# Start of the kernel: token-major loads for the first RMS norm, activation-table placement, and the order of the S5 parameter work

A Trainium2 kernel in raw Bass, reviewed for correctness before it was run.

## The reference

~~~python
import math
import jax, jax.numpy as jnp
from jax import lax
import numpy as np
D_MODEL = 1024
BATCH = 1
SEQ = 1024
DEPTH = 1
HEAD_DIM = 64
D_MIX = D_MODEL
SSM_GROUP = 16
SSM_WIDTH = D_MIX // 4
SSM_GROUPS = SSM_WIDTH // SSM_GROUP
SSM_STATE = 64
DSA_HEADS = (D_MIX - SSM_WIDTH) // (2 * HEAD_DIM)
FOX_HEADS = DSA_HEADS
DSA_WIDTH = DSA_HEADS * HEAD_DIM
FOX_WIDTH = FOX_HEADS * HEAD_DIM
DSA_PATTERNS = ((128, 1), (512, 4), (2048, 16))
DSA_BLOCK = 128
FOX_BLOCK = 128
D_FF = ((8 * D_MODEL // 3 + 255) // 256) * 256
IN_SIZES = (SSM_WIDTH, 3 * DSA_WIDTH, 3 * FOX_WIDTH, FOX_HEADS)
N_IN = sum(IN_SIZES)
RMS_EPS = 1e-6
kernel_name = 'hybrid_s5_dilated_fox_block'
def rms_norm(x, g):
    xf = x.astype(jnp.float32)
    y = xf * lax.rsqrt(jnp.mean(xf * xf, axis=-1, keepdims=True) + RMS_EPS)
    return (y * g.astype(jnp.float32)).astype(x.dtype)
def _complex_affine_combine(e1, e2):
    a1r, a1i, b1r, b1i = e1
    a2r, a2i, b2r, b2i = e2
    ar = a2r * a1r - a2i * a1i
    ai = a2r * a1i + a2i * a1r
    br = a2r * b1r - a2i * b1i + b2r
    bi = a2r * b1i + a2i * b1r + b2i
    return (ar, ai, br, bi)
def s5_mixer(u, log_dt, a_re, a_im, b_re, b_im, c_re, c_im, d_skip, w_glu, b_glu):
    bsz, seq, _ = u.shape
    dtype = u.dtype
    f32 = jnp.float32
    dt = jnp.exp(log_dt.astype(f32))[:, None]
    ar, ai = a_re.astype(f32), a_im.astype(f32)
    decay = jnp.exp(ar * dt)
    abar_re = decay * jnp.cos(ai * dt)
    abar_im = decay * jnp.sin(ai * dt)
    mag2 = ar * ar + ai * ai
    coef_re = ((abar_re - 1.0) * ar + abar_im * ai) / mag2
    coef_im = (abar_im * ar - (abar_re - 1.0) * ai) / mag2
    br, bi = b_re.astype(f32), b_im.astype(f32)
    bbar_re = coef_re[..., None] * br - coef_im[..., None] * bi
    bbar_im = coef_re[..., None] * bi + coef_im[..., None] * br
    ug = u.reshape(bsz, seq, SSM_GROUPS, SSM_GROUP)
    x_re = jnp.einsum('bsgc,gpc->sbgp', ug, bbar_re.astype(dtype))
    x_im = jnp.einsum('bsgc,gpc->sbgp', ug, bbar_im.astype(dtype))
    shape = x_re.shape
    elems = (jnp.broadcast_to(abar_re.astype(dtype), shape),
             jnp.broadcast_to(abar_im.astype(dtype), shape), x_re, x_im)
    _, _, h_re, h_im = lax.associative_scan(_complex_affine_combine, elems, axis=0)
    y = (jnp.einsum('sbgp,gcp->bsgc', h_re, c_re)
         - jnp.einsum('sbgp,gcp->bsgc', h_im, c_im))
    y = y.reshape(bsz, seq, SSM_WIDTH) + d_skip * u
    g = jax.nn.gelu(y)
    return g * jax.nn.sigmoid(g @ w_glu + b_glu)
def dilated_window_branch(q, k, v, window, dilation):
    bsz, seq, nh, dh = q.shape
    span = window // dilation
    blk = DSA_BLOCK
    length = seq // dilation
    nb = -(-length // blk)
    lp = nb * blk
    def to_strided(t):
        t = t.reshape(bsz, length, dilation, nh, dh)
        return jnp.pad(t, ((0, 0), (0, lp - length), (0, 0), (0, 0), (0, 0)))
    def key_blocks(t):
        t = jnp.pad(to_strided(t), ((0, 0), (blk, 0), (0, 0), (0, 0), (0, 0)))
        t = t.reshape(bsz, nb + 1, blk, dilation, nh, dh)
        return jnp.concatenate([t[:, :-1], t[:, 1:]], axis=2)
    qs = to_strided(q).reshape(bsz, nb, blk, dilation, nh, dh)
    ks, vs = key_blocks(k), key_blocks(v)
    s = jnp.einsum('bnqrhd,bnkrhd->bnrhqk', qs, ks).astype(jnp.float32)
    qi = jnp.arange(blk)[:, None]
    ki = jnp.arange(2 * blk)[None, :]
    dist = blk + qi - ki
    key_row = (jnp.arange(nb) * blk - blk)[:, None, None] + ki[None]
    valid = (dist >= 0) & (dist <= span) & (key_row >= 0)
    s = jnp.where(valid[None, :, None, None], s, -jnp.inf)
    m = jnp.max(s, axis=-1, keepdims=True)
    p = jnp.exp(s - m)
    den = jnp.sum(p, axis=-1, keepdims=True)
    o = jnp.einsum('bnrhqk,bnkrhd->bnqrhd', (p / den).astype(v.dtype), vs)
    lse = (m + jnp.log(den))[..., 0]
    o = o.reshape(bsz, lp, dilation, nh, dh)[:, :length].reshape(bsz, seq, nh, dh)
    lse = lse.transpose(0, 1, 4, 2, 3).reshape(bsz, lp, dilation, nh)[:, :length]
    return o, lse.reshape(bsz, seq, nh)
def dilated_attention(q, k, v):
    results = [dilated_window_branch(q, k, v, w, d) for (w, d) in DSA_PATTERNS]
    outs = jnp.stack([r[0] for r in results], axis=0)
    lses = jnp.stack([r[1] for r in results], axis=0)
    wts = jax.nn.softmax(lses, axis=0).astype(q.dtype)
    return jnp.einsum('pbsh,pbshd->bshd', wts, outs)
def forgetting_attention(q, k, v, log_f):
    bsz, seq, nh, dh = q.shape
    cum = jnp.cumsum(log_f, axis=1).transpose(0, 2, 1)
    outs = []
    for i in range(seq // FOX_BLOCK):
        q0, q1 = i * FOX_BLOCK, (i + 1) * FOX_BLOCK
        s = jnp.einsum('bqhd,bkhd->bhqk', q[:, q0:q1], k[:, :q1]).astype(jnp.float32)
        bias = cum[:, :, q0:q1, None] - cum[:, :, None, :q1]
        causal = jnp.arange(q0, q1)[:, None] >= jnp.arange(q1)[None, :]
        p = jax.nn.softmax(jnp.where(causal, s + bias, -jnp.inf), axis=-1)
        outs.append(jnp.einsum('bhqk,bkhd->bqhd', p.astype(v.dtype), v[:, :q1]))
    return jnp.concatenate(outs, axis=1)
def setup_inputs(seed: int = 0) -> dict:
    key = jax.random.key(seed)
    ks = jax.random.split(key, 24)
    f32 = jnp.float32
    L, D, G, P, C = DEPTH, D_MODEL, SSM_GROUPS, SSM_STATE, SSM_GROUP
    def nrm(k, shape, scale):
        return jax.random.normal(k, shape, f32) * scale
    def gain(k, shape):
        return 1.0 + 0.02 * jax.random.normal(k, shape, f32)
    n_idx = jnp.arange(P, dtype=f32)
    return {
        'x': jax.random.normal(ks[0], (BATCH, SEQ, D), f32),
        'g_pre_mix': gain(ks[1], (L, D)),
        'w_in': nrm(ks[2], (L, D, N_IN), D ** -0.5),
        'b_f': 1.0 + 3.0 * jax.random.uniform(ks[3], (L, FOX_HEADS), f32),
        'ssm_log_dt': jax.random.uniform(ks[4], (L, G), f32, math.log(1e-3), math.log(1e-1)),
        'ssm_a_re': -0.5 + 0.01 * jax.random.normal(ks[5], (L, G, P), f32),
        'ssm_a_im': math.pi * n_idx + 0.01 * jax.random.normal(ks[6], (L, G, P), f32),
        'ssm_b_re': nrm(ks[7], (L, G, P, C), (2 * C) ** -0.5),
        'ssm_b_im': nrm(ks[8], (L, G, P, C), (2 * C) ** -0.5),
        'ssm_c_re': nrm(ks[9], (L, G, C, P), (2 * P) ** -0.5),
        'ssm_c_im': nrm(ks[10], (L, G, C, P), (2 * P) ** -0.5),
        'ssm_d': nrm(ks[11], (L, SSM_WIDTH), 1.0),
        'w_glu': nrm(ks[12], (L, SSM_WIDTH, SSM_WIDTH), SSM_WIDTH ** -0.5),
        'b_glu': nrm(ks[13], (L, SSM_WIDTH), 0.01),
        'g_mix': gain(ks[14], (L, D_MIX)),
        'w_out': nrm(ks[15], (L, D_MIX, D), D_MIX ** -0.5),
        'g_post_mix': gain(ks[16], (L, D)),
        'g_pre_ffn': gain(ks[17], (L, D)),
        'w_gate_up': nrm(ks[18], (L, D, 2 * D_FF), D ** -0.5),
        'w_down': nrm(ks[19], (L, D_FF, D), D_FF ** -0.5),
        'g_post_ffn': gain(ks[20], (L, D)),
    }
def reference(x, g_pre_mix, w_in, b_f, ssm_log_dt, ssm_a_re, ssm_a_im, ssm_b_re, ssm_b_im,
              ssm_c_re, ssm_c_im, ssm_d, w_glu, b_glu, g_mix, w_out, g_post_mix,
              g_pre_ffn, w_gate_up, w_down, g_post_ffn):
    bsz, seq, _ = x.shape
    scale = HEAD_DIM ** -0.5
    offsets = [int(o) for o in np.cumsum(IN_SIZES)[:-1]]
    for l in range(DEPTH):
        h = rms_norm(x, g_pre_mix[l])
        proj = h @ w_in[l]
        u_ssm, qkv_dsa, qkv_fox, f_logit = jnp.split(proj, offsets, axis=-1)
        y_ssm = s5_mixer(u_ssm, ssm_log_dt[l], ssm_a_re[l], ssm_a_im[l], ssm_b_re[l],
                         ssm_b_im[l], ssm_c_re[l], ssm_c_im[l], ssm_d[l], w_glu[l], b_glu[l])
        qkv_dsa = qkv_dsa.reshape(bsz, seq, 3, DSA_HEADS, HEAD_DIM)
        y_dsa = dilated_attention(qkv_dsa[:, :, 0] * scale, qkv_dsa[:, :, 1], qkv_dsa[:, :, 2])
        qkv_fox = qkv_fox.reshape(bsz, seq, 3, FOX_HEADS, HEAD_DIM)
        log_f = jax.nn.log_sigmoid((f_logit + b_f[l]).astype(jnp.float32))
        y_fox = forgetting_attention(qkv_fox[:, :, 0] * scale, qkv_fox[:, :, 1],
                                     qkv_fox[:, :, 2], log_f)
        gm = g_mix[l]
        mixed = jnp.concatenate([
            rms_norm(y_ssm, gm[:SSM_WIDTH]),
            rms_norm(y_dsa.reshape(bsz, seq, DSA_WIDTH), gm[SSM_WIDTH:SSM_WIDTH + DSA_WIDTH]),
            rms_norm(y_fox.reshape(bsz, seq, FOX_WIDTH), gm[SSM_WIDTH + DSA_WIDTH:]),
        ], axis=-1)
        x = x + rms_norm(mixed @ w_out[l], g_post_mix[l])
        h = rms_norm(x, g_pre_ffn[l])
        gate, up = jnp.split(h @ w_gate_up[l], 2, axis=-1)
        x = x + rms_norm((jax.nn.silu(gate) * up) @ w_down[l], g_post_ffn[l])
    return x
_drawn_inputs = setup_inputs
def setup_inputs(seed=0):
    import zlib
    import numpy as np
    out = dict(_drawn_inputs(seed))
    spreads = {}
    factors = {'ssm_a_re': 8.0,
     'ssm_b_re': 3.358,
     'ssm_b_im': 3.402,
     'ssm_c_re': 3.332,
     'ssm_c_im': 3.374,
     'b_glu': 8.0,
     'g_mix': 3.541,
     'g_post_mix': 3.493,
     'g_pre_ffn': 3.466,
     'g_post_ffn': 5.126}
    for name, (base, spread) in spreads.items():
        noise = np.random.default_rng([zlib.crc32(name.encode()), seed]).standard_normal(out[name].shape)
        drawn = base * np.exp(spread * noise) if base else spread * noise
        out[name] = __import__('jax').numpy.asarray(drawn.astype(out[name].dtype))
    for name, factor in factors.items():
        out[name] = (out[name] * factor).astype(out[name].dtype)
    return out
~~~

## The kernel before

This version passed the check below.

Parts that the change does not touch are left out, as marked.

~~~python
import math
from contextlib import ExitStack
import numpy as np
import concourse.bass as bass
from concourse import mybir
P = 128
D = 1024
SEQ = 1024
KT = D // P
NT = SEQ // P
HALF = 512
DH = 64
NH = 6
SSM_W = 256
G, CH, ST = 16, 16, 64
TS = 8
NC = SEQ // TS
NJ = G // 2
ATT_W = NH * DH
D_FF = 2816
FT = D_FF // P
PARTS = (2, 4, 4, 4, 4, 4)
NCONV = 3
NPAIR = FT - NCONV
OPERANDS = ("A11", "S2", "A12", "S3", "S1", "A22", "S4")
SUMS = ("S1", "S2", "S3", "S4")
VW = 256
VF = VW + NH
NV = 2 * ATT_W // VW
EPS = 1e-6
MASKED = -1e30
QB = 2
UNITS = NT // QB
ORDER = (3, 0, 2, 1)
PLACE = tuple(ORDER.index(g) for g in range(UNITS))
LNC_W = SEQ - P + QB * P
PCS = UNITS * (UNITS + 1) // 2
PR_W = P * NT * (NT + 1) // 2
# ... lines 39 to 48 left out
C_QK = 0
C_FFN = C_QK + 4 * NH // 2
C_CONV = C_FFN + 2 * NCONV
# ... lines 52 to 62 left out
def block_kernel(nc, x_t, x_tok, gains, gain_rows, w_u, w_f, w_v, w_stream, w_out, w_down, s_par, s_bc, rows,
                 w_glu, b_f, lnc_dram, out_t):
    f32, f32r, bf16 = mybir.dt.float32, mybir.dt.float32r, mybir.dt.bfloat16
    ALU, ACT, AX = mybir.AluOpType, mybir.ActivationFunctionType, mybir.AxisListType
    ctx = ExitStack()
    with ctx:
        qk_dram = nc.dram_tensor("qk_scratch", (2, 4, NH // 2, P, SEQ), f32, kind="Internal").ap()
        v_dram = nc.dram_tensor("v_scratch", (2 * NH, P, NT, DH), f32, kind="Internal").ap()
        cum_dram = nc.dram_tensor("cum_scratch", (NH, SEQ), f32, kind="Internal").ap()
        hid_dram = nc.dram_tensor("hid_scratch", (P, FT, SEQ), f32, kind="Internal").ap()
        r_dram = nc.dram_tensor("r_scratch", (SEQ,), f32, kind="Internal").ap()
        x2_dram = nc.dram_tensor("x2_scratch", (P, NT, D), f32, kind="Internal").ap()
        qk_heads = qk_dram.rearrange("x a c (b d) n -> x a (c b) d n", b=2)
        def sem(name):
            return ctx.enter_context(nc.semaphore(name))
# ... lines 78 to 125 left out
        def sb(name, shape, dt=f32):
            return ctx.enter_context(nc.sbuf_tensor(name, shape, dt))
        def region(name, nbytes, *phases):
            out = {}
            for tensors in phases:
                with ExitStack() as phase:
                    for n, shape, dt in tensors:
                        out[n] = phase.enter_context(nc.sbuf_tensor(n, shape, dt))
            ctx.enter_context(nc.sbuf_tensor(name, [P, nbytes], mybir.dt.uint8))
            return out
        KB = 1024
# ... lines 137 to 189 left out
        r3 = region("sum_region", 32 * KB,
                    [("xt", [P, KT, SEQ], f32)],
                    [("vst", [P, NV, NT, VW], f32)],
                    [("hs", [P, 2, NJ, NC], f32), ("qk_hi", [P, 2, SEQ], f32r), ("qko", [P, 2, SEQ], f32),
# ... lines 194 to 202 left out
                    [("z", [P, NT, D], f32)])
        xt, vst, hs, qk_hi, qk_lo, qko, yn, fz, ya, xr, xu, t1_hi, t1_lo, t4_hi, t4_lo, z = (r3[n] for n in
            ("xt", "vst", "hs", "qk_hi", "qk_lo", "qko", "yn", "fz", "ya", "xr", "xu", "t1_hi", "t1_lo", "t4_hi", "t4_lo",
             "z"))
        t1_raw, t4_raw = r3["t1_raw"], r3["t4_raw"]
        r4 = region("chunk_region", 24 * KB + 4 * TS * (SSM_W + NH) + 64,
                    [("w_hi", [P, 2, KT, P], f32r), ("w_lo", [P, 2, KT, P], f32r), ("w_raw", [P, 2, KT, P], f32),
                     ("ug", [P, G, TS, CH], f32), ("fl", [P, NT, NH], f32)],
                    [("xq", [P, 4, D], f32)],
                    [("ud", [P, SSM_W // P, SEQ], f32)],
                    [("wo_lo", [P, KT, D], f32r)],
# ... lines 214 to 216 left out
                    [("x2r", [P, NT, D], f32)])
        w_hi, w_lo, w_raw, ug, fl, xq, ud, wo_lo, wo_raw, s_hi, s_lo, s_tmp, raw_a, x2r = (r4[n] for n in (
            "w_hi", "w_lo", "w_raw", "ug", "fl", "xq", "ud", "wo_lo", "wo_raw", "s_hi", "s_lo", "s_tmp", "raw_a", "x2r"))
        r5 = region("row_region", 4 * KB, [("rb", [P, SEQ], f32)], [("post_row", [P, D], f32)],
                    [("raw_a_up", [P, KT, P], f32)], [("last_row", [P, D], f32)])
# ... lines 222 to 226 left out
        mask_b = sb("mask_b", [P, P], bf16)
        ones = sb("ones", [P, P])
        sp = sb("sp", [P, 24, NJ])
        bc = sb("bc", [P, 4, NJ, CH])
# ... lines 231 to 233 left out
        pw_back = sb("pw_back", [P, 2, TS, NJ])
        warm = sb("warm", [P, 16])
        rn = sb("rn", [P, 4, 2 * NT])
        nm = sb("nm", [P, UNITS, QB])
        den = sb("den", [P, UNITS, QB])
        rden = sb("rden", [P, 2, QB])
        wp = sb("wp", [P, 2, 8, NJ])
        ssy = sb("ssy", [P, 4, 3 * NT])
        zs = sb("zs", [P, 3, NT, 6])
        bfs = sb("bfs", [NH, 1])
        f_raw = sb("f_raw", [P, KT, NH])
        ps = ctx.enter_context(nc.psum_tensor("ps", [P, 8, HALF], f32))
        (LDT, AR, AI, DT, ARDT, TH, DEC, RHO, KR, RR, SN, SH, CS, ABR, ABI, M1, MAG, CR, CI, TA, TB_, T1, T2,
         TC) = range(24)
        def q(n):
            return sp[:, n, :]
        GAIN_PRE, GAIN_MIX = range(2)
        ss = mb
        op_hi_c = op_hi[:].rearrange("p k (c t) -> p k t c", t=TS)
        ud_c = ud[:].rearrange("p k (c t) -> p k t c", t=TS)
        ol_c = ol[:].rearrange("p k (c t) -> p k t c", t=TS)
        junk = bc[:].rearrange("p a j c -> p (a j c)").bitcast(bf16)
        kl = hs[:].rearrange("p r j c -> p (r j) c")
        gt = mt[:].rearrange("p r j c -> p (r j) c")
        sg = mb[:].rearrange("p r j c -> p (r j c)").rearrange("p (t n) -> p t n", t=TS)
        ya_flat = ya[:].rearrange("p m h d -> p m (h d)")
        ssy_flat = ssy[:].rearrange("p a n -> p (a n)")
        v_raw = w_raw[:].rearrange("p s k n -> p (s k n)").rearrange("p (k n) -> p k n", n=VW)
        def half(h):
            return slice(h * HALF, (h + 1) * HALF)
        SSM_MIX = [(k, h) for k in range(SSM_W // P) for h in range(2)]
        ATT_MIX = ((2, 6, 4), (6, 8, 5))
        def tok(m):
            return slice(m * P, (m + 1) * P)
        SSM_BANK = (2, 3, 6, 7)
        EARLY = 2
        def ssm_bank(n):
            return ps[:, SSM_BANK[n], :].rearrange("p (t c) -> p t c", t=4)
        def h_block(k, h):
            return [(x[:, 4 * k:4 * k + 4, half(h)]) for x in (op_hi, ol)]
        B11, B12, B21, B22 = h_block(0, 0), h_block(0, 1), h_block(1, 0), h_block(1, 1)
        MOVING = {"A11": B11, "S2": (t2_hi, t2_lo), "A12": B21, "S3": (t3_hi, t3_lo), "S1": (t1_hi, t1_lo),
                  "A22": (t4_hi, t4_lo), "S4": B22}
        def raw_block(name, b):
            gate, up = (raw_b[:, 0], raw_b[:, 1]) if b else (raw_a[:], raw_a_up[:])
            chunk = gate if name[1] == "1" else up
            k = 4 * (int(name[2]) - 1)
            return chunk[:, k:k + 4, :]
        def sum_of(name, n):
            if isinstance(n, int) and n == 0:
                return s_tmp[:, OPERANDS.index(name)]
            return s_sum[:, SUMS.index(name)]
        def operand(name, n, b):
            return sum_of(name, n) if name in SUMS else raw_block(name, b)
        def product_bank(name):
            return ps[:, OPERANDS.index(name), :]
        def pairs(e, step):
            for n in range(2):
# ... lines 292 to 321 left out
        def split_high(e, c, m, j):
            if due(c * 2 - 2):
                e.wait_ge(mm_done, c * 2 - 2)
            e.wait_ge(w_loaded[j], m * 16 + 16)
            e.activation(w_hi[:, j, :, :], w_raw[:, j, :, :], ACT.Copy).then_inc(w_high, 1)
        def split_low(e, c, m, j):
            e.wait_ge(w_high, c + 1)
# ... lines 329 to 333 left out
        def ffn_high(e, c, m, j):
            e.wait_ge(mm_done, c * 2 - 2)
            e.wait_ge(w_loaded[j], m * 16 + 16)
            e.activation(w2_hi[:, j, :, :], w2_raw[:, j, :, :], ACT.Copy).then_inc(w_high, 1)
        def ffn_low(e, c, m, j):
            e.wait_ge(w_high, c + 1)
# ... lines 340 to 356 left out
        logs = [0]
        def rsqrt_in(e, norm, v, sums, n):
            e.tensor_scalar(v, sums, 1.0 / n, EPS, ALU.mult, ALU.add).then_inc(norm.mean, 1)
        def rsqrt_act(e, norm, y, v, count=1, table=True):
            if table:
                e.preload_act_table_set("natural_log_exp_and_others")
            e.wait_ge(norm.mean, count)
            logs[0] += 1
            e.activation(y, v, ACT.Ln).then_inc(ln_done, 1)
            e.wait_ge(ln_done, logs[0])
            e.activation(y, y, ACT.Exp, scale=-0.5).then_inc(norm.seed, 1)
        def rsqrt_out(e, link, norm, y, v, t, count=1):
            e.wait_ge(norm.seed, count)
# ... lines 370 to 378 left out
        def tile_seed(e, norm, i, m):
            e.wait_ge(norm.mean, m + 1)
            logs[0] += 1
            e.activation(stat(i, m, 3), stat(i, m, 2), ACT.Ln, scale=1.0 / D).then_inc(ln_done, 1)
            e.wait_ge(ln_done, logs[0])
            e.activation(stat(i, m, 3), stat(i, m, 3), ACT.Exp, scale=-0.5).then_inc(norm.seed, 1)
        def tile_rstd(e, link, norm, i, m):
            e.wait_ge(norm.seed, m + 1)
            link(e.scalar_tensor_tensor(out=stat(i, m, 4), in0=stat(i, m, 3), scalar=stat(i, m, 3), in1=stat(i, m, 2),
                                        op0=ALU.mult, op1=ALU.mult))
            link(e.tensor_scalar(stat(i, m, 4), stat(i, m, 4), -0.5 / D, 1.5, ALU.mult, ALU.add))
            link(e.tensor_tensor(stat(i, m, 5), stat(i, m, 3), stat(i, m, 4), ALU.mult))
        @block.sync
        def _(sync):
            sync.dma_start(g_sb[:], gains).then_inc(gains_in, 16)
            sync.dma_start(sp[:, 0:3, :], s_par).then_inc(par_in, 16)
            for k in range(KT):
                sync.dma_start(xt[:, k, :], x_t[:, k, :]).then_inc(x_in[k], 16)
                if k % 2 == 0:
                    sync.dma_start(u_raw[:, k:k + 2, :], w_u[:, k:k + 2, :]).then_inc(uf_in[k // 2], 16)
            sync.dma_start(bc[:], s_bc).then_inc(bc_in, 16)
            sync.dma_start(bfs[:], b_f).then_inc(bc_in, 16)
            sync.dma_start(f_raw[:], w_f).then_inc(bc_in, 16)
            for w in range(NV):
                if due(w):
                    sync.wait_ge(v_split, w)
                sync.dma_start(v_raw, w_v[w]).then_inc(v_in, 16)
                if w == 0:
                    for m in range(NT):
                        if m >= 4:
                            sync.wait_ge(n1s_norm.sums, m - 3)
                        sync.dma_start(xq[:, m % 4, :], x_tok[:, m, :]).then_inc(xq_in[m % 4], 16)
                if w == 1:
                    sync.wait_ge(n1s_norm.rstd, 1)
                    sync.dma_start(r_dram.rearrange("(m p) -> p m", p=P), rn[:, 0, 0:NT],
                                   allow_slow_non_contiguous=True).then_inc(r_out, 16)
                    sync.wait_ge(r_out, 16)
                    sync.dma_start(rn[:, 0, NT:2 * NT], r_dram.rearrange("(c t) -> c t", t=TS)).then_inc(r_in, 16)
                    sync.dma_start(rb[:], r_dram.partition_broadcast(P)).then_inc(r_in, 16)
            sync.wait_ge(v_split, NV)
            for j in range(2):
                load_chunk(sync, j, 0, j, w_stream[j])
            for w in range(NV):
                sync.wait_ge(v_scaled, NT * (w + 1))
                for h in range(4):
                    sync.dma_start(v_dram[4 * w + h], vst[:, w, :, h * DH:(h + 1) * DH]).then_inc(v_out, 16)
            def qk_load(c, j):
                sync.wait_ge(w_split, c + 1)
                sync.dma_start(w_raw[:, j, :, :], w_stream[c + 2]).then_inc(w_loaded[j], 16)
            def qk_store(c, j, kind, part):
                sync.wait_ge(qk_high, c + 1)
                sync.dma_start(qk_dram[0, kind, part], qk_hi[:, j, :].bitcast(f32)).then_inc(qk_out[j], 16)
                sync.wait_ge(qk_low, c + 1)
                sync.dma_start(qk_dram[1, kind, part], qk_lo[:, j, :].bitcast(f32)).then_inc(qk_out[j], 16)
            for part in range(NH // 2 - 1):
                with sync.Fori(0, 2) as i:
                    for j in range(2):
                        qk_load(i * 2 + (4 * part + j), j)
                        qk_store(i * 2 + (4 * part + j), j, i * 2 + j, part)
# ... lines 438 to 476 left out
            def load_x(m):
                sync.dma_start(xr[:, m % 2, :], x_tok[:, m, :]).then_inc(xr_in[m % 2], 16)
            sync.wait_ge(mix_mm, len(SSM_MIX))
            load_x(0)
# ... lines 481 to 567 left out
        BODY = [(j, g) for j in range(2) for g in ORDER]
        PIECES = [(j, g, b) for j, g in BODY for b in range(g + 1)]
# ... lines 570 to 581 left out
            def body(i, first, last):
                for n, (j, g) in enumerate(BODY):
                    prev = (i, *BODY[n - 1]) if n else (None if first else (i - 1, *BODY[-1]))
                    on = [shifted(PIECES, i, slot_of(j, g, b), 2, last) for b in range(g + 1)]
                    step(i, j, g, shifted(BODY, i, n, 2, last), prev, on, last)
            body(0, True, False)
            with e.Fori(1, NH - 1) as i:
                body(i, False, False)
            body(NH - 1, False, True)
        def width(g, r):
            return (QB * g + r + 1) * P
        def probs(g, r):
            q_ = QB * g + r
            at = P * q_ * (q_ + 1) // 2
            return pr[:, at:at + width(g, r)]
        def parts_of(g, b):
            return [(a, r) for a in range(2) for r in range(QB) if b < g or r >= a]
        def kept(tile, g, b):
            return tile[:, 0:len(parts_of(g, b)) * P]
        def score_banks(r):
            return ps[:, 2 * r:2 * r + 2, :].rearrange("p b n -> p (b n)")
        def outputs_bank(g):
            return ps[:, 6 + PLACE[g] % 2, 0:QB * P]
        def y_bank(g, r):
            return ps[:, 6 + PLACE[g] % 2, QB * P + r * DH:QB * P + (r + 1) * DH]
        @block.scalar
        def _(act):
            act.wait_ge(ones_set, 1)
            act.activation(warm[:, 15:16], ones[:, 0:1], ACT.Copy)
            act.wait_ge(gains_in, 16)
            for k in range(KT):
                act.wait_ge(x_in[k], 16)
                act.activation(op_hi[:, k, :], xt[:, k, :], ACT.Copy,
                               scale=g_sb[:, GAIN_PRE, k:k + 1]).then_inc(x_high, 1)
                if k % 2 == 0:
                    act.wait_ge(uf_in[k // 2], 16)
                    act.activation(uh[:, k:k + 2, :], u_raw[:, k:k + 2, :], ACT.Copy).then_inc(uf_high, 1)
                if k == 1:
                    act.wait_ge(par_in, 16)
                    act.activation(q(DT), q(LDT), ACT.Exp).then_inc(par_act, 1)
                if k == 2:
                    act.wait_ge(par_dve, 1)
                    act.activation(q(DEC), q(ARDT), ACT.Exp)
                    act.activation(q(RHO), q(ARDT), ACT.Exp, scale=float(TS)).then_inc(par_act, 1)
            def v_high(w):
                act.wait_ge(v_in, 16 * (w + 1))
                if due(NT * (w - 1)):
                    act.wait_ge(v_mm, NT * (w - 1))
                act.activation(vh[:, w % 2, :, 0:VW], v_raw, ACT.Copy).then_inc(v_high_done, 1)
            act.wait_ge(bc_in, 16 * 3)
            act.activation(vh[:, 0, :, VW:VF], f_raw[:], ACT.Copy)
            v_high(0)
            for m in range(NT):
                act.wait_ge(xq_in[m % 4], 16 * (m // 4 + 1))
                act.activation(xq[:, m % 4, :], xq[:, m % 4, :], ACT.Square,
                               accum_out=rn[:, 3, m:m + 1]).then_inc(n1s_norm.sums, 1)
            act.wait_ge(par_dve, 2)
            act.activation(q(SN), q(RR), ACT.Sin)
            act.activation(q(SH), q(RR), ACT.Sin, scale=0.5).then_inc(par_act, 1)
            rsqrt_act(act, n1s_norm, rn[:, 0, 0:NT], rn[:, 1, 0:NT])
            act.wait_ge(uf_mm, 1)
            for k in range(SSM_W // P):
                for h in range(2):
                    act.activation(ud[:, k, half(h)], ps[:, 2 * k + h, :], ACT.Copy).then_inc(uf_copied, 1)
            for b in range(TS // 2):
                act.wait_ge(ud_mm, b + 1)
                act.activation(ug[:, :, 2 * b:2 * b + 2, :].rearrange("p g t c -> p t g c"),
                               ps[:, b, :].rearrange("p (t g c) -> p t g c", t=2, c=CH), ACT.Copy).then_inc(uf_copied, 1)
            act.wait_ge(n1s_norm.rstd, 1)
            act.wait_ge(x_split, KT)
            for w in range(NV):
                if w + 1 < NV:
                    v_high(w + 1)
                for m in range(NT):
                    if w == NV - 1 and m == 4:
                        split_high(act, 0, 0, 0)
                    act.wait_ge(v_mm, NT * w + m + 1)
                    if w == 0:
                        act.activation(fl[:, m, :], ps[:, 4 + m % 4, VW:VF], ACT.Copy, scale=rn[:, 0, m:m + 1])
                    act.activation(vst[:, w, m, :], ps[:, 4 + m % 4, 0:VW], ACT.Copy,
                                   scale=rn[:, 0, m:m + 1]).then_inc(v_scaled, 1)
            act.wait_ge(f_abs, 1)
            act.preload_act_table_set("natural_log_exp_and_others")
            act.activation(fz[:, 1, :], fz[:, 1, :], ACT.Exp).then_inc(f_exp, 1)
            act.wait_ge(f_exp, 1)
            act.activation(fz[:, 1, :], fz[:, 1, :], ACT.Ln, bias=ones[0:NH, 0:1]).then_inc(f_ln, 1)
            for a in range(4):
                act.wait_ge(s5_pe, S5_PE["ut_mm"] + a + 1)
                ins = act.activation(ut[:, 4 * a:4 * a + 4, :], quarter(a), ACT.Copy)
            ins.then_inc(s5_act, 1)
            def qk_high_parts(c, j):
                act.wait_ge(evacuated, c * 2 + 2)
                if due(c - 1):
                    act.wait_ge(qk_out[j], c * 16 - (16 * j))
                act.activation(qk_hi[:, j, :], qko[:, j, :], ACT.Copy).then_inc(qk_high, 1)
            def next_split(c, m, j, n):
                ahead(split_high, act, c, m, j)
# ... lines 679 to 683 left out
            for a in range(4):
                act.wait_ge(s5_pe, S5_PE["mb_mm"] + a + 1)
                ins = act.activation(mb[:, a // 2, 4 * (a % 2):4 * (a % 2) + 4, :], quarter(a), ACT.Copy)
            ins.then_inc(s5_act, 1)
            for a in range(4):
                act.wait_ge(s5_pe, S5_PE["kl_mm"] + a + 1)
                ins = act.activation(kl[0:CH, group_at(a, 0):group_at(a, 3) + 1:2, :],
                                     ps[0:CH, 4 + a, :].rearrange("p (g c) -> p g c", g=4), ACT.Copy)
            ins.then_inc(s5_act, 1)
            steps(act, 4, 8, qk_step, peel=2)
# ... lines 694 to 696 left out
            for a in range(4):
                act.wait_ge(s5_pe, S5_PE["gt_mm"] + a + 1)
                ins = act.activation(gt[:, 4 * a:4 * a + 4, :], quarter(a), ACT.Copy)
            ins.then_inc(s5_act, 1)
            act.wait_ge(s5_dve, S5_DVE["glu_sum"] + 1)
# ... lines 702 to 704 left out
            for t in range(TS):
                ins = act.activation(sg[:, t, :], yn[:, t, :], ACT.Square, accum_out=ssy[:, 0, t:t + 1])
            ins.then_inc(s5_act, 1)
            act.wait_ge(v_out, 16 * 4 * NV)
            act.wait_ge(s5_act, S5_ACT["y_ssm_sq"] + 1)
            act.dma_start(lnc[:], lnc_dram).then_inc(lnc_in, 16)
            act.dma_start(vv[:, 0, :, :], v_dram[0]).then_inc(values_in[0], 16)
            rsqrt_act(act, nm_norm, ssy[:, 2, 0:NT], ssy[:, 1, 0:NT])
            qk_high_parts(10, 0)
            qk_high_parts(11, 1)
            def exp_row(i, j, g, r):
# ... lines 716 to 720 left out
                act.wait_ge(row_max_done, u * 2 + (r + 1))
                act.activation(probs(g, r), score_banks(r)[:, 0:width(g, r)], ACT.Exp, scale=-1.0,
                               bias=nm[:, g, r:r + 1], accum_out=den[:, g, r:r + 1]).then_inc(exp_done, 1)
            def pt_high(i, j, g, b):
# ... lines 725 to 728 left out
                act.activation(kept(pth[:, slot % 4, :], g, b), kept(ps[:, 4 + slot % 2, :], g, b),
                               ACT.Copy).then_inc(pt_high_done, 1)
            def ot_copy(i, j, g):
                if due(unit(i, j, g) - 1):
                    act.wait_ge(yt_mm, unit(i, j, g) - 1)
                act.wait_ge(pv_done, piece(i, j, g, g) + 1)
                act.activation(ot[:, PLACE[g] % 2, :], outputs_bank(g), ACT.Copy).then_inc(ot_done, 1)
            def act_unit(i, j, g, ahead_, prev, on, last):
                if prev:
                    ot_copy(*prev)
                for b in range(max(g + 1, 2)):
                    if b < len(on) and on[b]:
                        pt_high(*on[b])
                    if b < QB and ahead_:
                        exp_row(*ahead_, b)
            act.preload_act_table_set("natural_log_exp_and_others")
            for g in ORDER[:2]:
                for r in range(QB):
# ... lines 747 to 751 left out
            def ssm_high(n):
                k, h = SSM_MIX[n]
                act.wait_ge(mix_mm, n + 1)
                act.activation(op_hi_c[:, k, 4 * h:4 * h + 4, :], ssm_bank(n), ACT.Copy,
                               scale=g_sb[:, GAIN_MIX, k:k + 1]).then_inc(mix_high, 1)
            def att_high(m):
                for n, (lo, hi, bank) in enumerate(ATT_MIX):
                    act.wait_ge(mix_mm, len(SSM_MIX) + 2 * m + n + 1)
                    act.activation(op_hi[:, lo:hi, tok(m)], att_bank(lo, hi, bank), ACT.Copy).then_inc(mix_high, 1)
            def z_squares(m):
                act.wait_ge(z_mm, m + 1)
                for n in range(2):
                    ins = act.activation(junk[:, half(n)], ps[:, 2 * (m % 2) + n, :], ACT.Square, accum_out=stat(0, m, n))
                ins.then_inc(zo_norm.sums, 1)
            def x2_squares(m):
                act.wait_ge(x2_done, m + 1)
                for n in range(2):
                    ins = act.activation(junk[:, half(n)], xu[:, half(n)], ACT.Square, accum_out=stat(1, m, n))
                ins.then_inc(h2_norm.sums, 1)
            def h2_high_part(m):
                for q in range(2):
                    act.wait_ge(ht_mm, 2 * m + q + 1)
                    act.activation(op_hi[:, 4 * q:4 * q + 4, tok(m)], h2_bank(q), ACT.Copy).then_inc(h2_high, 1)
            for n in range(EARLY):
                ssm_high(n)
# ... lines 777 to 807 left out
            def operand_high(name, n, b):
# ... lines 809 to 815 left out
                else:
                    act.wait_ge(sw_in[b], n * 16 + (32 - 16 * b))
                act.activation(s_hi[:, j], operand(name, n, b), ACT.Copy).then_inc(s_high, 1)
            def t_high_part(t_hi, t_raw, n):
                act.wait_ge(t_diff, n + 1)
                act.activation(t_hi[:], t_raw[:], ACT.Copy).then_inc(t_high, 1)
            for h in range(2):
                silu(0, h, True)
# ... lines 824 to 837 left out
            def down_high(p, wide, k):
                hid_hi, _, hid_raw, wd_hi, _, wd_raw = down_set(p)
                if wide:
                    act.wait_ge(wd_in[p % 2], p // 2 * 16 + 16)
                    act.activation(wd_hi[:, k, :], wd_raw[:, k, :], ACT.Copy).then_inc(wd_high, 1)
                else:
                    act.wait_ge(hid_in[p % 2], p // 2 * 16 + 16)
                    act.activation(hid_hi[:, k, :], hid_raw[:, k, :], ACT.Copy).then_inc(hid_high, 1)
            def act_strassen(n, b):
                def ahead_(name):
# ... lines 848 to 850 left out
                if due(n):
                    act.wait_ge(s_add, n * 9)
                act.activation(ev[:, 0], product_bank("A11"), ACT.Copy).then_inc(s_act, 1)
                ahead_("A11")
                ahead_("S2")
# ... lines 856 to 867 left out
            for p in range(1, len(PARTS)):
                for k in range(PARTS[p]):
                    down_high(p, False, k)
                    down_high(p, True, k)
            act.preload_act_table_set("natural_log_exp_and_others")
            for m in range(NT):
                act.wait_ge(dn_out, (len(PARTS) - 1) * 2 * NT + 2 * m + 2)
                for n in range(2):
                    ins = act.activation(junk[:, half(n)], z[:, m, half(n)], ACT.Square, accum_out=stat(2, m, n))
                ins.then_inc(ze_norm.sums, 1)
                tile_seed(act, ze_norm, 2, m)
        @block.vector
        def _(dve):
# ... lines 881 to 887 left out
            def cmul(o_re, o_im, a_re, a_im, b_re, b_im, t1, t2):
# ... lines 889 to 893 left out
                link(tt(o_im, t1, t2, ALU.add))
            dve.memset(ones[:], 1.0).then_inc(ones_set, 1)
            def decay_and_angle():
                dve.wait_ge(par_act, 1)
                link(tt(q(ARDT), q(AR), q(DT), ALU.mult))
                tt(q(TH), q(AI), q(DT), ALU.mult).then_inc(par_dve, 1)
            def reduced_angle():
                dve.wait_ge(par_dve, 1)
                magic = 12582912.0
                link(dve.tensor_scalar(q(KR), q(TH), 1.0 / (2 * math.pi), magic, ALU.mult, ALU.add))
# ... lines 904 to 906 left out
                c3 = 2 * math.pi - c1 - c2
                link(dve.scalar_tensor_tensor(out=q(RR), in0=q(KR), scalar=-c1, in1=q(TH), op0=ALU.mult, op1=ALU.add))
                link(dve.scalar_tensor_tensor(out=q(RR), in0=q(KR), scalar=-c2, in1=q(RR), op0=ALU.mult, op1=ALU.add))
                link(dve.scalar_tensor_tensor(out=q(RR), in0=q(KR), scalar=-c3, in1=q(RR), op0=ALU.mult, op1=ALU.add))
                pi = 3.1415925
                dve.tensor_scalar(q(RR), q(RR), pi, -pi, ALU.min, ALU.max).then_inc(par_dve, 1)
            def coefficient():
                dve.wait_ge(par_act, 3)
                link(tt(q(CS), q(SH), q(SH), ALU.mult))
                link(dve.tensor_scalar(q(CS), q(CS), -2.0, 1.0, ALU.mult, ALU.add))
                link(tt(q(ABR), q(DEC), q(CS), ALU.mult))
                link(tt(q(ABI), q(DEC), q(SN), ALU.mult))
                dve.tensor_scalar(q(M1), q(ABR), -1.0, None, ALU.add)
                tt(q(MAG), q(AR), q(AR), ALU.mult)
# ... lines 921 to 955 left out
            def chunk_rotations():
                dve.tensor_copy(wp[:, 0, 7, :], q(CS))
                link(dve.tensor_copy(wp[:, 1, 7, :], q(SN)))
                src = 7
                squarings = [7, 7, 0] + list(range(1, 7))
                for dst in squarings:
                    cmul(q(T1), q(T2), wp[:, 0, src], wp[:, 1, src], wp[:, 0, src], wp[:, 1, src], q(TA), q(TB_))
                    dve.tensor_copy(wp[:, 0, dst, :], q(T1))
                    link(dve.tensor_copy(wp[:, 1, dst, :], q(T2)))
                    src = dst
                dve.tensor_copy(q(TC), q(T1)).then_inc(powers, 1)
            between = {1: decay_and_angle, 3: reduced_angle}
            dve.wait_ge(gains_in, 16)
            for k in range(KT):
                dve.wait_ge(x_high, k + 1)
                dve.scalar_tensor_tensor(out=op_lo[:, k, :], in0=xt[:, k, :], scalar=g_sb[:, GAIN_PRE, k:k + 1],
                                         in1=op_hi[:, k, :].bitcast(f32), op0=ALU.mult,
                                         op1=ALU.subtract).then_inc(x_split, 1)
                if k % 2 == 0:
                    dve.wait_ge(uf_high, k // 2 + 1)
                    tt(ul[:, k:k + 2, :], u_raw[:, k:k + 2, :], uh[:, k:k + 2, :].bitcast(f32),
                       ALU.subtract).then_inc(uf_split, 1)
                if k in between:
                    between[k]()
            def v_low(w):
                dve.wait_ge(v_high_done, w + 1)
                if w == 0:
                    tt(vl[:, 0, :, VW:VF], f_raw[:], vh[:, 0, :, VW:VF].bitcast(f32), ALU.subtract)
                tt(vl[:, w % 2, :, 0:VW], v_raw, vh[:, w % 2, :, 0:VW].bitcast(f32), ALU.subtract).then_inc(v_split, 1)
            v_low(0)
            dve.wait_ge(n1s_norm.sums, NT)
            rsqrt_in(dve, n1s_norm, rn[:, 1, 0:NT], rn[:, 3, 0:NT], D)
            rsqrt_out(dve, link, n1s_norm, rn[:, 0, 0:NT], rn[:, 1, 0:NT], rn[:, 2, 0:NT])
            coefficient()
            input_matrix()
            v_low(1)
            abar_powers()
            chunk_rotations()
            v_low(2)
            dve.wait_ge(r_in, 32)
            dve.wait_ge(uf_copied, 2 * SSM_W // P + TS // 2)
            rs = rn[:, 0, NT:2 * NT]
            tt(ug[:], ug[:], rs.unsqueeze(1).unsqueeze(3).to_broadcast((P, G, TS, CH)),
               ALU.mult).then_inc(uf_scaled, 1)
            split_low(dve, 0, 0, 0)
            dve.wait_ge(f_mm, 1)
            dve.wait_ge(bc_in, 16 * 3)
            f_in = ps[0:NH, 2:4, :].rearrange("p b n -> p (b n)")
            link(dve.tensor_scalar(fz[:, 0, :], f_in, bfs[:, 0:1], None, ALU.add))
            dve.scalar_tensor_tensor(out=fz[:, 1, :], in0=fz[:, 0, :], scalar=-1.0, in1=fz[:, 0, :], op0=ALU.mult,
                                     op1=ALU.min).then_inc(f_abs, 1)
            shape = (P, NJ, TS, CH)
            a_re, a_im = (pw_back[:, r].rearrange("p l j -> p j l").unsqueeze(3).to_broadcast(shape) for r in range(2))
            b_re, b_im = (bbar[:, r].unsqueeze(2).to_broadcast(shape) for r in range(2))
            m_re, m_im = (mt[:, r].rearrange("p j (s c) -> p j s c", s=TS) for r in range(2))
            u1, u2 = (hs[:, r].rearrange("p j (s c) -> p j s c", s=TS) for r in range(2))
            def evacuate_qk(c, m, j):
                if due(m * 32):
                    dve.wait_ge(qk_out[j], m * 32)
                for h in range(2):
                    dve.wait_ge(mm_done, c * 2 + (h + 1))
                    dve.scalar_tensor_tensor(out=qko[:, j, half(h)], in0=ps[:, 2 * j + h, :],
                                             scalar=DH ** -0.5 if j == 0 else 1.0, in1=rb[:, half(h)],
# ... lines 1019 to 1037 left out
            link(tt(fz[:, 1, :], fz[:, 1, :], fz[:, 0, :], ALU.subtract))
            dve.tensor_tensor_scan(out=fz[:, 0, :], data0=ones[0:NH, 0:1].to_broadcast((NH, SEQ)), data1=fz[:, 1, :],
                                   initial=0.0, op0=ALU.mult, op1=ALU.add).then_inc(f_cum, 1)
            qk_step(3, 1, 1, 3)
# ... lines 1042 to 1096 left out
            def row_max(i, j, g, r):
# ... lines 1098 to 1107 left out
                dve.tensor_tensor_reduce(out=score_banks(r)[:, 0:w], in0=score_banks(r)[:, 0:w], in1=bias,
                                         scale=-1.0, scalar=3e38, op0=ALU.add, op1=ALU.min,
                                         accum_out=nm[:, g, r:r + 1]).then_inc(row_max_done, 1)
            def pt_low(i, j, g, b):
# ... lines 1112 to 1182 left out
            def residual(m):
                dve.wait_ge(zo_norm.sums, m + 1)
                tile_mean(dve, zo_norm, 0, m)
                tile_rstd(dve, link, zo_norm, 0, m)
                if m:
                    dve.wait_ge(x2_out, 16 * m)
                    dve.wait_ge(h2_norm.sums, m)
                for n in range(2):
                    link(dve.scalar_tensor_tensor(out=xu[:, half(n)], in0=ps[:, 2 * (m % 2) + n, :], scalar=stat(0, m, 5),
# ... lines 1192 to 1195 left out
            def normalized(m):
                dve.wait_ge(h2_norm.sums, m + 1)
                tile_mean(dve, h2_norm, 1, m)
                tile_rstd(dve, link, h2_norm, 1, m)
# ... lines 1200 to 1335 left out
            def result(m):
                dve.wait_ge(ze_norm.sums, m + 1)
                tile_mean(dve, ze_norm, 2, m)
                tile_rstd(dve, link, ze_norm, 2, m)
# ... lines 1340 to 1522 left out
        def _(pe):
            pe.wait_ge(x_high, 1)
            pe.wait_ge(uf_high, 1)
            U_TILES = [(n, slice(n * P, (n + 1) * P)) for n in range(SSM_W // P)]
# ... lines 1527 to 1529 left out
            for k in range(KT):
                pe.wait_ge(x_split, k + 1)
                pe.wait_ge(uf_split, k // 2 + 1)
                for n, cols in U_TILES:
# ... lines 1534 to 1770 left out
            LAST_READ = {"S2": 1, "A12": 2, "S3": 3, "S1": 5, "A22": 6, "S4": 8}
# ... lines 1772 to 1868 left out
def kernel(**inputs):
# ... lines 1870 to 1873 left out
    args = {n: nc.dram_tensor(n, a.shape, mybir.dt.from_np(a.dtype), kind="ExternalInput").ap()
            for n, a in arrays.items()}
    out = nc.dram_tensor("out_t", (P, NT, D), mybir.dt.float32, kind="ExternalOutput").ap()
# ... lines 1877 to 1880 left out
~~~

## The change

The token-major rows for the first norm's sums of squares no longer recycle the four `xq` slots. Rows 4 to 7 land in the first four slices of `xt`, each as soon as the split of that slice is done, so the loads run ahead of the squares. The log/exp table is loaded once at the start, so `rsqrt_act` needs no load of its own. The two sines move behind the norm and the `ud` copies, and `v_low(1)` moves ahead of the S5 coefficients so that the value projection is fed sooner.

~~~diff
--- before.py
+++ after.py
@@ -260,8 +260,10 @@
         ssy_flat = ssy[:].rearrange("p a n -> p (a n)")
         v_raw = w_raw[:].rearrange("p s k n -> p (s k n)").rearrange("p (k n) -> p k n", n=VW)
         def half(h):
             return slice(h * HALF, (h + 1) * HALF)
+        def token_rows(m):
+            return xq[:, m, :] if m < 4 else xt[:, m - 4, :]
         SSM_MIX = [(k, h) for k in range(SSM_W // P) for h in range(2)]
         ATT_MIX = ((2, 6, 4), (6, 8, 5))
         def tok(m):
             return slice(m * P, (m + 1) * P)
@@ -405,10 +407,10 @@
                 sync.dma_start(v_raw, w_v[w]).then_inc(v_in, 16)
                 if w == 0:
                     for m in range(NT):
                         if m >= 4:
-                            sync.wait_ge(n1s_norm.sums, m - 3)
-                        sync.dma_start(xq[:, m % 4, :], x_tok[:, m, :]).then_inc(xq_in[m % 4], 16)
+                            sync.wait_ge(x_split, m - 3)
+                        sync.dma_start(token_rows(m), x_tok[:, m, :]).then_inc(xq_in[m % 4], 16)
                 if w == 1:
                     sync.wait_ge(n1s_norm.rstd, 1)
                     sync.dma_start(r_dram.rearrange("(m p) -> p m", p=P), rn[:, 0, 0:NT],
                                    allow_slow_non_contiguous=True).then_inc(r_out, 16)
@@ -605,10 +607,9 @@
         def y_bank(g, r):
             return ps[:, 6 + PLACE[g] % 2, QB * P + r * DH:QB * P + (r + 1) * DH]
         @block.scalar
         def _(act):
-            act.wait_ge(ones_set, 1)
-            act.activation(warm[:, 15:16], ones[:, 0:1], ACT.Copy)
+            act.preload_act_table_set("natural_log_exp_and_others")
             act.wait_ge(gains_in, 16)
             for k in range(KT):
                 act.wait_ge(x_in[k], 16)
                 act.activation(op_hi[:, k, :], xt[:, k, :], ACT.Copy,
@@ -632,18 +633,20 @@
             act.activation(vh[:, 0, :, VW:VF], f_raw[:], ACT.Copy)
             v_high(0)
             for m in range(NT):
                 act.wait_ge(xq_in[m % 4], 16 * (m // 4 + 1))
-                act.activation(xq[:, m % 4, :], xq[:, m % 4, :], ACT.Square,
+                if m >= 4:
+                    act.wait_ge(x_split, m - 3)
+                act.activation(token_rows(m), token_rows(m), ACT.Square,
                                accum_out=rn[:, 3, m:m + 1]).then_inc(n1s_norm.sums, 1)
-            act.wait_ge(par_dve, 2)
-            act.activation(q(SN), q(RR), ACT.Sin)
-            act.activation(q(SH), q(RR), ACT.Sin, scale=0.5).then_inc(par_act, 1)
-            rsqrt_act(act, n1s_norm, rn[:, 0, 0:NT], rn[:, 1, 0:NT])
+            rsqrt_act(act, n1s_norm, rn[:, 0, 0:NT], rn[:, 1, 0:NT], table=False)
             act.wait_ge(uf_mm, 1)
             for k in range(SSM_W // P):
                 for h in range(2):
                     act.activation(ud[:, k, half(h)], ps[:, 2 * k + h, :], ACT.Copy).then_inc(uf_copied, 1)
+            act.wait_ge(par_dve, 2)
+            act.activation(q(SN), q(RR), ACT.Sin)
+            act.activation(q(SH), q(RR), ACT.Sin, scale=0.5).then_inc(par_act, 1)
             for b in range(TS // 2):
                 act.wait_ge(ud_mm, b + 1)
                 act.activation(ug[:, :, 2 * b:2 * b + 2, :].rearrange("p g t c -> p t g c"),
                                ps[:, b, :].rearrange("p (t g c) -> p t g c", t=2, c=CH), ACT.Copy).then_inc(uf_copied, 1)
@@ -985,11 +988,11 @@
             v_low(0)
             dve.wait_ge(n1s_norm.sums, NT)
             rsqrt_in(dve, n1s_norm, rn[:, 1, 0:NT], rn[:, 3, 0:NT], D)
             rsqrt_out(dve, link, n1s_norm, rn[:, 0, 0:NT], rn[:, 1, 0:NT], rn[:, 2, 0:NT])
+            v_low(1)
             coefficient()
             input_matrix()
-            v_low(1)
             abar_powers()
             chunk_rotations()
             v_low(2)
             dve.wait_ge(r_in, 32)
~~~

## The check

The check is the build for the chip, then a run in the instruction-level simulator with its race detector on. The run must end, and the outputs must be finite and agree with the reference within bounds. The ways it can end:

A. it passes
B. a data race: two accesses to the same memory (SBUF, PSUM or DRAM) that nothing orders, a PSUM bank conflict among them
C. a semaphore race: a wait that different increments can meet, or an increment or clear that is not ordered with a wait and can change what the wait sees
D. deadlock or hang: instructions wait on each other for ever, whether the build finds the cycle, the simulator stops, or the run times out
E. NaN or inf turns up in an output or on the way
F. wrong values: finite, but they differ from the reference by more than the check allows
G. a read of memory that was never written or still holds another tile's data, or an access out of bounds
H. the build refuses the kernel: no space, an operand or instruction that the hardware rules do not allow, or a check of the builder such as low-precision accumulation
I. the chip stops the program with an error

## The review, before the run

**Semaphore `xq_in[m % 4]`.** This is the riskiest part. Each of the four semaphores still serves two loads, m and m+4, each adding 16. ACT waits `16 * (m // 4 + 1)`: 16 for row m, then 32 for row m+4.

Before the change, load m+4 was issued behind `sync.wait_ge(n1s_norm.sums, m - 3)`. ACT had then already passed the wait for 16 and squared that slot, so only one load per semaphore was in flight. Now the gate is `sync.wait_ge(x_split, m - 3)`. That semaphore counts DVE's splits of the feature-major `xt` slices and says nothing about `xq`.

With numbers for m=0 and m=4:
- Sync issues the load of `xq[:, 0, :]` onto `xq_in[0]`, then rows 1 to 3.
- It waits `x_split >= 1` and issues the load of `xt[:, 0, :]`, also onto `xq_in[0]`.
- ACT reaches its wait for 16 only after all eight `x_high` copies, `bc_in` and `v_high(0)`, so both loads are normally out by then.

Nothing orders row 4's increments after ACT's wait for 16. That wait can be met by row 4 alone or by a mixture of both loads. The Trainium skill's page "DMA: Bandwidth & Descriptors" says completion is not FIFO per issuing engine and asks for one semaphore per in-flight slot. Being on one sync queue therefore does not help.

The added `act.wait_ge(x_split, m - 3)` applies only to m >= 4 and does not touch this. The wait for 32 is sound because it needs both loads. The same fault holds for all four pairs. As a data consequence, the square of `xq[:, 0, :]` may read before its load has landed.

**Reuse of `xt`.** ACT reads `xt[:, k, :]` and signals `x_high`. DVE waits for it, reads the slice and signals `x_split`. Sync waits `x_split >= m - 3`, which is k = m-4. The overwrite is ordered after both readers. `D` and `SEQ` are both 1024, so the row shapes match.

**`vst` and `hs` over `xt`.** The `vst` writes follow `act.wait_ge(n1s_norm.rstd, 1)`, which follows DVE's wait for `n1s_norm.sums` at `NT`. All eight squares are complete by then. The first use of `hs` shown on DVE is later still. Safe.

**`ud` over `xq`.** The `ud` copies follow `rsqrt_act`, whose wait on `norm.mean` implies all eight sums. Safe.

**`ones`.** ACT no longer waits `ones_set`. Its use shown, `bias=ones[0:NH, 0:1]`, follows `f_abs`, a DVE increment long after the memset. The kernel already lets a later instruction's increment cover earlier ones on the same engine, as with `DEC` and `RHO`. Safe.

**Activation tables.** Between the preload and the `Ln`, ACT runs only Copy, Exp and Square. Both Exp and Ln are in the preloaded set, so `table=False` is consistent. Sin comes afterwards, and a later preload restores log/exp before `fz`.

**Sines.** `par_act` still reaches 3 on `SH`. `coefficient()` waits for 3, and `RR` is untouched in between. Safe.

**`v_low(1)` moved up.** DVE waits `v_high_done >= 2`, and ACT issues `v_high(1)` after the `ud` copies, the sines and the `ug` copies. ACT's remaining needs are `uf_mm`, `par_dve` at 2, `ud_mm`, `rstd` and `x_split`. DVE has already supplied its share of these. The second `v_in` needs only `v_split >= 1`, from `v_low(0)`. No cycle appears unless hidden PE code makes `ud_mm` wait for the S5 coefficients, which is unlikely.

**Sync progress.** The waits for `x_split` 1 to 4 depend only on loads already issued. No hang.

**Numerics.** The same squares and the same `rsqrt` are computed. No PSUM bank changes owner.

The place that deserves the least trust is the pair of loads on each `xq_in[m % 4]` with ACT's wait for 16.

Chances: A 12, B 8, C 73, D 3, E 1, F 1, G 1, H 1, I 0.

Forecast: C

## The result

The version failed with a semaphore race.

~~~text
SemaphoreRace: Activation (I-554) waits for semaphore $132 xq_in0 >= 16, which can be met by SP (I-70) (incremented it to 16) and also by SP (I-75) (incremented it to 32): on hardware the wait may pass after either.
~~~

## The repair

A later version passed the same check. Against the failing version:

~~~diff
--- before.py
+++ after.py
@@ -257,18 +257,20 @@
         gt = mt[:].rearrange("p r j c -> p (r j) c")
         sg = mb[:].rearrange("p r j c -> p (r j c)").rearrange("p (t n) -> p t n", t=TS)
         ya_flat = ya[:].rearrange("p m h d -> p m (h d)")
         ssy_flat = ssy[:].rearrange("p a n -> p (a n)")
         v_raw = w_raw[:].rearrange("p s k n -> p (s k n)").rearrange("p (k n) -> p k n", n=VW)
         def half(h):
             return slice(h * HALF, (h + 1) * HALF)
         def token_rows(m):
             return xq[:, m, :] if m < 4 else xt[:, m - 4, :]
+        def rows_at(m):
+            return (xq_in[m], 16) if m < 4 else (x_in[m - 4], 32)
         SSM_MIX = [(k, h) for k in range(SSM_W // P) for h in range(2)]
         ATT_MIX = ((2, 6, 4), (6, 8, 5))
         def tok(m):
             return slice(m * P, (m + 1) * P)
         SSM_BANK = (2, 3, 6, 7)
         EARLY = 2
         def ssm_bank(n):
             return ps[:, SSM_BANK[n], :].rearrange("p (t c) -> p t c", t=4)
         def h_block(k, h):
@@ -403,19 +405,19 @@
             sync.dma_start(f_raw[:], w_f).then_inc(bc_in, 16)
             for w in range(NV):
                 if due(w):
                     sync.wait_ge(v_split, w)
                 sync.dma_start(v_raw, w_v[w]).then_inc(v_in, 16)
                 if w == 0:
                     for m in range(NT):
                         if m >= 4:
                             sync.wait_ge(x_split, m - 3)
-                        sync.dma_start(token_rows(m), x_tok[:, m, :]).then_inc(xq_in[m % 4], 16)
+                        sync.dma_start(token_rows(m), x_tok[:, m, :]).then_inc(rows_at(m)[0], 16)
                 if w == 1:
                     sync.wait_ge(n1s_norm.rstd, 1)
                     sync.dma_start(r_dram.rearrange("(m p) -> p m", p=P), rn[:, 0, 0:NT],
                                    allow_slow_non_contiguous=True).then_inc(r_out, 16)
                     sync.wait_ge(r_out, 16)
                     sync.dma_start(rn[:, 0, NT:2 * NT], r_dram.rearrange("(c t) -> c t", t=TS)).then_inc(r_in, 16)
                     sync.dma_start(rb[:], r_dram.partition_broadcast(P)).then_inc(r_in, 16)
             sync.wait_ge(v_split, NV)
             for j in range(2):
@@ -627,21 +629,19 @@
             def v_high(w):
                 act.wait_ge(v_in, 16 * (w + 1))
                 if due(NT * (w - 1)):
                     act.wait_ge(v_mm, NT * (w - 1))
                 act.activation(vh[:, w % 2, :, 0:VW], v_raw, ACT.Copy).then_inc(v_high_done, 1)
             act.wait_ge(bc_in, 16 * 3)
             act.activation(vh[:, 0, :, VW:VF], f_raw[:], ACT.Copy)
             v_high(0)
             for m in range(NT):
-                act.wait_ge(xq_in[m % 4], 16 * (m // 4 + 1))
-                if m >= 4:
-                    act.wait_ge(x_split, m - 3)
+                act.wait_ge(*rows_at(m))
                 act.activation(token_rows(m), token_rows(m), ACT.Square,
                                accum_out=rn[:, 3, m:m + 1]).then_inc(n1s_norm.sums, 1)
             rsqrt_act(act, n1s_norm, rn[:, 0, 0:NT], rn[:, 1, 0:NT], table=False)
             act.wait_ge(uf_mm, 1)
             for k in range(SSM_W // P):
                 for h in range(2):
                     act.activation(ud[:, k, half(h)], ps[:, 2 * k + h, :], ACT.Copy).then_inc(uf_copied, 1)
             act.wait_ge(par_dve, 2)
             act.activation(q(SN), q(RR), ACT.Sin)
~~~

## Which parts matter

Each of these was run through the same check:

- only the part of the repair at lines 266 to 266 (from `SSM_MIX = [(k, h) for k in range(SSM_W // P) for h in range(2)]`) of the failing version: failed with a semaphore race, as before
- the repair without its part at lines 412 to 412 (from `sync.dma_start(token_rows(m), x_tok[:, m, :]).then_inc(xq_in[m % 4], 1`) of the failing version: failed with a semaphore race, as before
- the repair without its part at lines 636 to 638 (from `act.wait_ge(xq_in[m % 4], 16 * (m // 4 + 1))`) of the failing version: deadlocked ("DeadlockException: Deadlock detected! / simulate(): machine quiescent with 64 timeline(s) still parked — deadlock: /   core 0 I-2015: parked on SemWait { wait: SyncWait { sync_type: semaphore, id: 235, ant_name: Some("n1s_sums"), wait_mode: sem_ge_imm, wait_value: Some(8), wait_reg: None }, receive_overhead_ns: 7 }")

## Why

The fault is two loads that share one semaphore with nothing ordering the second load after the wait on the first. Row m and row m+4 both end in `.then_inc(xq_in[m % 4], 16)`. ACT waits `act.wait_ge(xq_in[m % 4], 16 * (m // 4 + 1))`, which is 16 for rows 0 to 3 and 32 for rows 4 to 7.

In the passing version, sync issued row 4 behind `sync.wait_ge(n1s_norm.sums, m - 3)`, a wait for 1. ACT raises `n1s_norm.sums` to 1 with the square of row 0, which stands after its wait for 16. The second increment therefore could not exist until that wait had passed.

The change gave rows 4 to 7 their own memory in `xt` and gated them with `sync.wait_ge(x_split, m - 3)`. DVE raises `x_split` after reading `xt[:, k, :]`. That orders the overwrite of `xt` correctly, but it does not depend on ACT having waited for `xq_in`. ACT passes that wait only after its eight `op_hi` copies, the wait on `bc_in` and `v_high(0)`.

The tool's message fits this count. Sync issues rows 0 to 3, one wait and then row 4. If row 0 is I-70, the wait is I-74 and row 4 is I-75, the two SP instructions named. They bring `xq_in0` to 16 and to 32. I-554 is ACT's wait for row 0, the only wait for 16 on that semaphore in the code shown. The other three pairs have the same form, but the message names only `xq_in0`.

The repair adds `rows_at`. Rows 0 to 3 keep `xq_in[m]` at 16, so each `xq_in` now gets one increment. Rows 4 to 7 use `x_in[m - 4]` and wait for 32.

That sharing is ordered:
- ACT waits `x_in[k]` for 16 before the copy that raises `x_high`.
- DVE waits for `x_high` before the split that raises `x_split`.
- Sync waits `x_split >= m - 3` before the load that brings `x_in[m - 4]` to 32.

So the wait for 16 has passed before the second increment can be issued. This cures the race; it does not merely silence the check.

The runs of parts show that producer and consumer must change together:
- The helper alone does nothing; the race stayed.
- With sync still incrementing `xq_in[m % 4]`, the race stayed, because both loads still raise `xq_in[0]`.
- With only sync changed, the kernel deadlocked. In code order, sync's load of row 4 now raises `x_in[0]`, and ACT then waits `xq_in[0] >= 32`, which stops at 16. By the code, ACT squares four rows and parks there. The printed waiter wants `n1s_sums >= 8`, which matches `dve.wait_ge(n1s_norm.sums, NT)`: DVE waits for ACT, and ACT for an increment that never comes.

The repair also drops ACT's `act.wait_ge(x_split, m - 3)`. Full arrival of row m already implies it, since sync issued that load after the same wait. Keeping that wait in the repaired version was not run.

The table preload, `table=False`, the moved sines and the moved `v_low(1)` remain in the version that passed, so none of them causes the fault by itself. Four extra semaphores for rows 4 to 7, if that many are free, should also serve (not run).

## On a chip

It could do harm on a chip: ACT might square part of an `xq` row before that row's load has landed, which would give a wrong sum of squares for those tokens. This rests on the Trainium skill's page "DMA: Bandwidth & Descriptors", which reports stale data on trn2 when two DMAs in flight share a semaphore and early engine completions of the second fill the count. ACT reaches the wait late, so timing may often hide it; no chip run is shown.

## The review in hindsight

The review was right in both cause and letter. The deciding step was to ask what the replaced gate had ordered: "ACT had then already passed the wait for 16 and squared that slot, so only one load per semaphore was in flight." It then saw that `x_split` says nothing about that wait, and it set aside the added ACT wait on `x_split` as applying only to m >= 4.

One statement is too strong: the wait "can be met by row 4 alone or by a mixture of both loads". By the skill page an engine's increment lands only after that engine's earlier writes. Both loads come from one sync queue, and by that page a 128-partition tile uses all 16 engines. The danger on the chip is thus the mixture, some engines counted twice while others still owe row 0.

Its safe verdicts on `xt`, `ud`, the tables and the reordered DVE work agree with the repaired version, which keeps those edits and passes.

## What to carry to other kernels

When a load gets a new buffer and its gate is swapped for one that protects that buffer, check what else the old gate ordered. A gate on a consumer's progress may also keep a second increment on a shared semaphore behind the wait for the first. Give each in-flight load its own semaphore; where one is shared, it is enough that every wait for the earlier load's full count is provably passed before the later load is issued. Change the increment and the wait together: changing only one here left the race or caused a deadlock.
